# A change to a kernel

A Trainium2 kernel in Tile for eight cores. Each change is traced through the code before it is run; then its result is given, and at the end why.

## The inputs

From the reference program:

~~~python
D_MODEL = 1024
BATCH = 1
SEQ = 256
DEPTH = 2
D_MIX = D_MODEL
HG_HEADS = 4
HG_DK = 128
HG_DV = 128
HG_W = HG_HEADS * HG_DV
HG_CHUNK = 64
NSA_HEADS = 8
NSA_KV_HEADS = 2
NSA_DH = 64
NSA_G = NSA_HEADS // NSA_KV_HEADS
NSA_W = NSA_HEADS * NSA_DH
KV_W = NSA_KV_HEADS * NSA_DH
CMP_BLOCK = 32
CMP_STRIDE = 16
CMP_HIDDEN = 128
SLC_BLOCK = 64
SLC_TOPK = 16
SLC_Q_BLOCK = 64
WINDOW = 512
Q_BLOCK = 128
FORCE_SCORE = 1e4
ROPE_THETA = 500000.0
ROPE_DIM = NSA_DH // 4
PLE_DIM = 256
RMS_EPS = 1e-6
IN_SPLITS = (HG_W,) * 5 + (NSA_W,) + (KV_W,) * 6 + (3 * NSA_HEADS, NSA_W)
IN_COLS = 5 * HG_W + NSA_W + 6 * KV_W + 3 * NSA_HEADS + NSA_W
kernel_name = "hymba_hgrn2_nsa_trunk"
_drawn_inputs = setup_float32
def setup_float32(seed: int = 0) -> dict:
    key = jax.random.key(0)
    ks = jax.random.split(key, 16)
    n = jax.random.normal
    f32 = jnp.float32
    return {
        "x": n(ks[0], (BATCH, SEQ, D_MODEL), f32),
        "p": n(ks[1], (DEPTH, BATCH, SEQ, PLE_DIM), f32),
        "norm_g": 1.0 + 0.05 * n(ks[2], (DEPTH, D_MODEL), f32),
        "w_in": n(ks[3], (DEPTH, D_MODEL, IN_COLS), f32) * D_MODEL ** -0.5,
        "hgrn_lb": 0.5 * n(ks[4], (DEPTH, HG_HEADS * HG_DK), f32),
        "hgrn_onorm_g": 1.0 + 0.05 * n(ks[5], (DEPTH, HG_DV), f32),
        "nsa_qnorm_g": 1.0 + 0.05 * n(ks[6], (DEPTH, NSA_DH), f32),
        "nsa_knorm_g": 1.0 + 0.05 * n(ks[7], (DEPTH, 3, NSA_DH), f32),
        "cmp_pe": 0.1 * n(ks[8], (DEPTH, 2, CMP_BLOCK, NSA_DH), f32),
        "cmp_w1": n(ks[9], (DEPTH, 2, CMP_BLOCK * NSA_DH, CMP_HIDDEN), f32) * (CMP_BLOCK * NSA_DH) ** -0.5,
        "cmp_w2": n(ks[10], (DEPTH, 2, CMP_HIDDEN, NSA_DH), f32) * CMP_HIDDEN ** -0.5,
        "w_out": n(ks[11], (DEPTH, D_MIX, D_MODEL), f32) * (0.5 * D_MIX ** -0.5),
        "ple_norm_g": 1.0 + 0.05 * n(ks[12], (DEPTH, D_MODEL), f32),
        "w_pg": n(ks[13], (DEPTH, D_MODEL, D_MODEL), f32) * D_MODEL ** -0.5,
        "w_pp": n(ks[14], (DEPTH, PLE_DIM, D_MODEL), f32) * (0.5 * PLE_DIM ** -0.5),
    }
def setup_float32(seed=0):
    import zlib
    import numpy as np
    out = dict(_drawn_inputs(seed))
    spreads = {}
    factors = {'norm_g': 3.066,
     'hgrn_onorm_g': 7.117,
     'nsa_qnorm_g': 8.0,
     'nsa_knorm_g': 8.0,
     'cmp_pe': 7.868,
     'ple_norm_g': 24.582}
    for name, (base, spread) in spreads.items():
        noise = np.random.default_rng([zlib.crc32(name.encode()), seed]).standard_normal(out[name].shape)
        drawn = base * np.exp(spread * noise) if base else spread * noise
        out[name] = __import__('jax').numpy.asarray(drawn.astype(out[name].dtype))
    for name, factor in factors.items():
        out[name] = (out[name] * factor).astype(out[name].dtype)
    return out
def setup_inputs():
    return {k: jnp.asarray(v).astype(jnp.bfloat16) for k, v in setup_float32(0).items()}
~~~

## The kernel

This version passes the check below. Parts that the changes do not touch are left out, as marked.

~~~python
import numpy as np
import concourse.bass as bass
from concourse import mybir
F32, BF, F16 = mybir.dt.float32, mybir.dt.bfloat16, mybir.dt.float16
AF = mybir.ActivationFunctionType
OP = mybir.AluOpType
AX = mybir.AxisListType
EPS = 1e-6
G8 = [list(range(8))]
ALL = ("core_a", "core_b", "hbm")
LEV = (1, 2, 4, 8, 16, 32)
def input_shard_spec():
    return {"p": (None, None, ALL, None)}
def bc(ap, axis, n):
    a = ap.unsqueeze(axis)
    s = list(a.shape)
    s[axis] = n
    return a.to_broadcast(s)
def custom(ap, off, dims):
    return bass.AP(tensor=ap.tensor, offset=ap.offset + off, ap=[list(ap.ap[0])] + [list(d) for d in dims])
def tables():
    i = np.arange(128)
    ident = np.eye(128, dtype=np.float32)
    lev = [ident]
    s = i[:, None]
    for h in LEV:
        j = np.arange(64)
        t = ((j // h) * 2 * h + h + j % h)[None, :]
        lev.append(((s // (2 * h) == t // (2 * h)) & ((s // h) % 2 == 0)).astype(np.float32))
    h16 = np.concatenate([ident] + lev + [-ident], 1).astype(np.float16)
    tri = np.where(i[None, :] <= i[:, None], 0.0, -1e30).astype(np.float32)
    neg1 = np.concatenate([np.zeros((128, 128), np.float32), tri], 1)
    c = np.arange(16)
    q = np.arange(256)
    ok = (16 * c[None, :] + 31 <= q[:, None]) & (c[None, :] < 15)
    cn = np.where(ok, 0.0, -1e30).astype(np.float32)
    cneg = cn.reshape(2, 128, 16).transpose(1, 0, 2).reshape(128, 32)
    cnegT = np.zeros((128, 256), np.float32)
    cnegT[0:16] = cn.T
    b16 = np.concatenate([ident, neg1, tri.T, cneg, cnegT], 1).astype(mybir.dt.np(BF))
    pos = np.arange(256, dtype=np.float32)
    inv = (np.float32(500000.0) ** (-np.arange(0, 16, 2, dtype=np.float32) / np.float32(16))).astype(np.float32)
    ang = (pos[:, None] * inv[None, :]).astype(np.float32)
    co, si = np.cos(ang), np.sin(ang)
    C = np.concatenate([co, co], 1).reshape(2, 128, 16).transpose(1, 0, 2)
    S = np.concatenate([-si, si], 1).reshape(2, 128, 16).transpose(1, 0, 2)
    blk = (i[:, None] % 32 == i[None, :] % 32).astype(np.float32)
    f32 = np.concatenate([blk, C.reshape(128, 32), S.reshape(128, 32)], 1).astype(np.float32)
    return b16, h16, f32
def kernel(tc, ins, outs):
    nc = tc.nc
    V, A, P, T, SP = nc.vector, nc.scalar, nc.gpsimd, nc.tensor, nc.sync
    b16, h16, f32 = tables()
    tb = nc.inline_tensor(b16, name="tab_b")
    th = nc.inline_tensor(h16, name="tab_h")
    tf = nc.inline_tensor(f32, name="tab_f")
    with tc.sbuf_pool(name="sb", bufs=1) as sb, tc.psum_pool(name="ps", bufs=1) as ps, tc.manual_schedule():
        cnt = [0]
        def S(shape, dt=F32, tag=None):
            cnt[0] += 1
            return sb.tile(list(shape), dt, name=f"s{cnt[0]}", tag=tag or f"s{cnt[0]}")
        def B(i, shape=(128, 512), dt=F32):
            cnt[0] += 1
            return ps.tile(list(shape), dt, name=f"p{cnt[0]}", tag=f"b{i}")
        def mm(out, l, r, st=True, sp=True, tp=None):
            kw = {} if tp is None else {"tile_position": tp}
            return T.matmul(out, lhsT=l, rhs=r, start=st, stop=sp, skip_group_check=True, **kw)
        xs = S([128, 2, 1024], BF)
        X = ins["x"][0].rearrange("(t p) d -> p t d", p=128)
        SP.dma_start(out=xs[:, 0, :], in_=X[:, 0, :])
        A.dma_start(out=xs[:, 1, :], in_=X[:, 1, :])
        var = S([128, 2], F32)
        V.memset(var[:], 1.0)
        A.activation(var[:, 0:1], var[:, 1:2], AF.Square)
        mhalf = S([128, 2], F32)
        P.memset(mhalf[:], -0.5)
        pdm = S([128, 1], F32)
        P.memset(pdm[:], 1.0)
        P.tensor_tensor(pdm[:], pdm[:], mhalf[:, 0:1], OP.pow)
        ch = S([128, 768], F16)
        A.dma_start(out=ch[:], in_=th[:, :])
        idh, m0, nidh = ch[:, 0:128], ch[:, 128:256], ch[:, 640:768]
        masks = ch[:, 256:640].rearrange("p (l t) -> p l t", l=6)
        rows = S([36, 128], BF)
        A.dma_start(out=rows[0:16, :], in_=ins["norm_g"][:, :].rearrange("l (k p) -> (l k) p", p=128))
        A.dma_start(out=rows[16:32, :], in_=ins["ple_norm_g"][:, :].rearrange("l (k p) -> (l k) p", p=128))
        cb = S([128, 800], BF)
        A.dma_start(out=cb[:], in_=tb[:, :])
        cf = S([128, 192], F32)
        A.dma_start(out=cf[:], in_=tf[:, :])
        blk = cf[:, 0:128]
        ropC = cf[:, 128:160].rearrange("p (t c) -> p t c", t=2)
        ropS = cf[:, 160:192].rearrange("p (t c) -> p t c", t=2)
        P.dma_start(out=rows[32:34, :], in_=ins["hgrn_onorm_g"][:, :])
        gq = S([128, 2, 64], BF)
        P.dma_start(out=gq[:], in_=ins["nsa_qnorm_g"][:, :].unsqueeze(0).to_broadcast([128, 2, 64]))
        gk = S([128, 2, 192], BF)
        P.dma_start(out=gk[:], in_=ins["nsa_knorm_g"][:, :, :].rearrange("l b d -> l (b d)").unsqueeze(0).to_broadcast([128, 2, 192]))
        pe_s = S([128, 64], BF)
        P.dma_start(out=pe_s[:], in_=ins["cmp_pe"][:, :, :, :].rearrange("l k t d -> (l k t) d"))
        cw2 = S([128, 4, 64], BF)
        P.dma_start(out=cw2[:], in_=ins["cmp_w2"][:, :, :, :].rearrange("l k h d -> h (l k) d"))
        idb, neg1, triT = cb[:, 0:128], cb[:, 128:384], cb[:, 384:512]
        tri = cb[:, 256:384]
        cneg = cb[:, 512:544].rearrange("p (t c) -> p t c", t=2)
        cnegT = cb[0:16, 544:800]
# ... lines 107 to 117 left out
        def lin(h0, n0, per):
            return nc.s_assert_within(h0 + isN * (n0 - h0) + base + (rN if per == 128 else r2N) * per, 0, 4376 - per)
# ... lines 120 to 122 left out
        def ldma(dst, src):
            SP.dma_start(out=dst, in_=src)
            pend.append(dst)
            if len(pend) > 3:
                SP.keepalive_nop([SP.lower_ap(pend[-4])])
        of = {}
        def load_w(l):
            W = ins["w_in"][l].rearrange("(k p) n -> p k n", p=128)
            def ld(o, n, src):
                ldma(wts[l][:, :, o:o + n], W[:, :, bass.ds(src, n)])
            for j in range(2):
                ld(128 + 64 * j, 64, ko[j])
            if not of:
                of["q"] = SP.snap(lin(0, 2560, 128))
            ld(0, 128, of["q"])
            if "v" not in of:
                of["v"] = [SP.snap(lin(1024 + 64 * j, 3456 + 256 * j, 64)) for j in range(2)]
            for j in range(2):
                ld(256 + 64 * j, 64, of["v"][j])
            ldma(wts[l][:, :, 384:408], W[:, :, 3840:3864])
            if l == 0:
                SP.dma_start(out=lbr[:], in_=ins["hgrn_lb"][:, bass.ds(r * 128, 128)])
                of["c"] = [SP.snap(lin(1536 + 64 * j, 3072 + 128 * j, 64)) for j in range(2)]
                of["z"] = SP.snap(lin(2048, 3864, 128))
            for j in range(2):
                ld(408 + 64 * j, 64, of["c"][j])
            load_cw1(l)
            ld(536, 128, of["z"])
        cw1 = [S([128, 32, 128], BF) for _ in range(2)]
        wo = [S([128, 1024], BF) for _ in range(2)]
        wg = [S([128, 8, 1024], BF) for _ in range(2)]
        wp = [S([128, 2, 1024], BF) for _ in range(2)]
        def load_cw1(l):
            for kv in range(2):
                W = ins["cmp_w1"][l, kv].rearrange("(t d) h -> d t h", d=64)
                for q in range(2):
                    ldma(cw1[l][kv * 64:kv * 64 + 64, 16 * q:16 * q + 16], W[:, 16 * q:16 * q + 16])
        def load_big(dst, src, nk):
            W = src.rearrange("(k p) n -> p k n", p=128)
            for k in range(nk):
                ldma(dst[:, k, :], W[:, k, :])
# ... lines 164 to 168 left out
        SP.dma_start(out=psb[:], in_=ins["p"][:, 0].rearrange("l t e -> t l e"))
# ... lines 170 to 178 left out
        ones1 = S([128, 1], F32)
        o128 = S([128, 1], BF)
        KT = S([128, 2, 2, 256], F16)
        kcB = S([128, 2, 16], F16)
        VC = S([16, 65], F16)
        Vv = S([128, 2, 2, 65], F16)
        KC = [S([128, 288], F16) for _ in range(2)]
        def warm(n, bank=7):
            j = B(bank, (128, 512))
            for _ in range(n):
                mm(j[:], ch[:, 0:128], ch[:, 0:512])
        dx = S([128, 2, 128], F16)
        hg0 = S([128, 8, 8, 32], F16)
        gcol = S([128, 34], F32)
        pt = B(6, (128, 34), BF)
        V.memset(oneh[:], 1.0)
        V.memset(epsc[:], EPS)
        V.memset(ones1[:], 1.0)
        V.memset(o128[:], 1.0 / 128)
        V.memset(KT[:], 0.0)
        V.memset(kcB[:], 0.0)
        V.memset(VC[:], 1.0)
        V.memset(Vv[:], 1.0)
        pidr = nc.partition_id()
        vn = V.snap(V.partition_id() % 4 * 2)
        warm(3)
        xT = [[B(2 * t + i, (128, 4, 128)) for i in range(2)] for t in range(2)]
        vare = S([128, 2], F32)
        for t in range(2):
            V.tensor_scalar(vare[:, t:t + 1], var[:, t:t + 1], EPS, None, OP.add)
            P.tensor_tensor(vare[:, t:t + 1], vare[:, t:t + 1], mhalf[:, 0:1], OP.pow)
            V.tensor_scalar(dx[:, t, :], idh, vare[:, t:t + 1], None, OP.mult)
            if t == 0:
                T.transpose(pt[:], rows[0:34, :], idb[0:34, 0:34])
                V.tensor_copy(gcol[:], pt[:])
            for k in range(8):
                mm(xT[t][k // 4][:, k % 4, :], xs[:, t, k * 128:k * 128 + 128], dx[:, t, :])
        for t in range(2):
            V.tensor_tensor(hg0[:, 0:4, 4 * t:4 * t + 4, :].rearrange("p k r c -> p k (r c)"), xT[t][0][:], bc(gcol[:, 0:4], 2, 128), OP.mult)
            for k in range(4, 8):
                A.activation(hg0[:, k, 4 * t:4 * t + 4, :].rearrange("p r c -> p (r c)"), xT[t][1][:, k - 4, :], AF.Copy, scale=gcol[:, k:k + 1])
        def setup_late():
            pl = B(6, (128, 2), BF)
            T.transpose(pl[:], lbr[:], idb[0:2, 0:2])
            lbt = S([128, 2], F32)
            V.tensor_copy(lbt[:], pl[:])
            lbc = S([128, 4], F32)
            P.memset(lbc[:, 0:2], 0.5)
            dl = S([128, 1], F32)
            P.tensor_tensor(dl[:], lbt[:, 1:2], lbt[:, 0:1], OP.subtract)
            A.activation(dl[:], dl[:], AF.Tanh, scale=0.5)
            P.tensor_scalar(lbc[:, 3:4], dl[:], -0.25, 0.25, OP.mult, OP.add)
            P.tensor_scalar(lbc[:, 2:3], lbc[:, 3:4], -1.0, 1.0, OP.mult, OP.add)
            nb = S([128, 2], F32)
            P.tensor_scalar(nb[:, 0:1], lbc[:, 1:2], -1.0, None, OP.mult)
            P.tensor_scalar(nb[:, 1:2], lbc[:, 3:4], -1.0, None, OP.mult)
            return lbc, nb
        Gv = S([128, 2, 4, 64], F32)
# ... lines 237 to 249 left out
        def odd(ap, h):
            return ap.rearrange("p (b two c) -> p b two c", two=2, c=h)[:, :, 1, :]
        def hgrn(l, hg, yT):
            w = wts[l]
            def hk(k):
                return hg[:, k].rearrange("p r c -> p (r c)")
            def ht(k, t):
                return hg[:, k, 4 * t:4 * t + 4].rearrange("p r c -> p (r c)")
# ... lines 258 to 266 left out
            QK = S([128, 2, 256], F16, "hqk")
# ... lines 268 to 281 left out
            def vproj(t):
                for k in range(8):
                    mm(vp[:, t, :], ht(k, t), w[:, k, 256:384], k == 0, k == 7)
            gz = B(5, (128, 2, 256))
            fill = [(j, k) for j in (1, 0) for k in range(8)]
            def gzproj(n):
                for _ in range(n):
                    if fill:
                        j, k = fill.pop(0)
                        mm(gz[:, j, :], w[:, k, 408 + j * 128:536 + j * 128], hk(k), k == 0, k == 7)
# ... lines 292 to 295 left out
            def gmat(i, n=64):
                return B(2 + i % 2, (128, 2, n))
            def update(h):
                nb_ = 256 // (2 * h)
                dst = custom(QK[:], h, [[256 - h, 2], [2 * h, nb_], [1, h]])
                mul = custom(tot[:], offs[h], [[1, 2], [2, nb_], [0, h]])
                V.tensor_tensor(dst, dst, mul, OP.mult)
            def G(i, h):
                g = gmat(i)
                for t in range(2):
                    mm(g[:, t, :].rearrange("p (b c) -> p b c", c=h), QK[:, 1, t * 128:t * 128 + 128], odd(QK[:, 0, t * 128:t * 128 + 128], h))
                return g
            oT = B(6, (128, 256))
            def PV(i, h):
                for t in range(2):
                    mm(odd(oT[:, t * 128:t * 128 + 128], h), v[:, t, :], gm[:, i, t, :].rearrange("p (b c) -> p b c", c=h), False, False)
            vproj(0)
            g0 = gmat(0, 128)
            g = G(1, 1)
            for t in range(2):
                mm(g0[:, t, :], QK[:, 1, t * 128:t * 128 + 128], q0[:, t * 128:t * 128 + 128])
            vproj(1)
            A.activation(v[:], vp[:], AF.Copy)
            update(1)
            V.tensor_tensor(gm0[:], g0[:], bc(m0, 1, 2), OP.mult)
            z16 = S([128, 256], F32, "hz")
            tz = S([128, 2, 256], F32, "htz")
# ... lines 323 to 363 left out
            for t in range(2):
                V.tensor_scalar(dg[:, t, :], idh, ro[:, t:t + 1], None, OP.mult)
            vr = B(3, (128, 256))
            mm(vr[:], oneh[:], dg[:].rearrange("p t q -> p (t q)"))
            V.tensor_tensor(yT[:].rearrange("p s t -> p (s t)"), y1[:], vr[:], OP.mult)
        def nsa(l, hg, yT):
            w = wts[l]
            def hk(k):
                return hg[:, k].rearrange("p r c -> p (r c)")
            def ht(k, t):
                return hg[:, k, 4 * t:4 * t + 4].rearrange("p r c -> p (r c)")
            sqd = S([128, 1], F32, "nsqd")
            A.activation(sqd[:], epsc[:], AF.Sqrt)
            tk = [B(t, (128, 408)) for t in range(2)]
            cz = B(2, (128, 256))
            hh_ = [B(6, (128, 17)), B(7, (128, 17))]
            usq = S([128, 2, 4, 64], F32, "nusq")
            ss = S([128, 2, 4], F32, "nss")
            rs = S([128, 2, 4], F32, "nrs")
            UG = S([128, 2, 4, 64], F16, "nug")
            N16 = S([128, 2, 2, 64], F16, "nn16")
            t1 = S([128, 2, 4, 16], F32, "nt1")
            t2 = S([128, 2, 4, 16], F32, "nt2")
            NR = S([128, 2, 6, 64], F16, "nNR")
            QT = S([128, 2, 256], F16, "nqt")
            gt = S([128, 2, 6], F32, "ngt")
            def proj(t):
                for k in range(8):
                    mm(tk[t][:], ht(k, t), w[:, k, 0:408], k == 0, k == 7)
            def stat(t, ev=False):
                A.activation(usq[:, t].rearrange("p v d -> p (v d)"), tk[t][:, 0:256], AF.Square, scale=0.125)
                V.tensor_tensor(UG[:, t], tk[t][:, 0:256].rearrange("p (v d) -> p v d", v=4), Gv[:, l], OP.mult)
                V.tensor_reduce(ss[:, t], usq[:, t], AX.X, OP.add)
                swp = custom(UG[:, t], 8, [[64, 4], [-8, 2], [1, 8]])
                P.tensor_tensor(t2[:, t].rearrange("p v (a b) -> p v a b", a=2), swp,
                                bc(ropS[:, t, :].rearrange("p (a b) -> p a b", a=2), 1, 4), OP.mult)
                V.tensor_tensor(t1[:, t], UG[:, t, :, 0:16], bc(ropC[:, t, :], 1, 4), OP.mult)
                V.tensor_copy(N16[:, t], UG[:, t, 0:2, :])
                if ev:
                    A.activation(KT[0:64, :, 0, 0:128], kT[0][0][0:64], AF.Copy)
                    A.activation(KT[64:128, :, 1, 0:128], kT[0][0][64:128], AF.Copy)
                A.activation(ss[:, t], ss[:, t], AF.Sqrt, bias=epsc[:])
                V.tensor_tensor(UG[:, t, :, 0:16], t1[:, t], t2[:, t], OP.add)
                V.reciprocal(rs[:, t], ss[:, t])
                V.tensor_tensor(NR[:, t, 2:6], UG[:, t], bc(rs[:, t], 2, 64), OP.mult)
                V.tensor_tensor(NR[:, t, 0:2], N16[:, t], bc(rs[:, t, 0:2], 2, 64), OP.mult)
            def vgate(t):
                A.activation(Vv[:, t, :, 0:64], tk[t][:, 256:384].rearrange("p (b d) -> p b d", b=2), AF.Copy)
                V.tensor_copy(gt[:, t].rearrange("p (b h) -> p b h", b=3), tk[t][:, 384:408].rearrange("p (b e) -> p b e", b=3)[:, :, bass.ds(vn, 2)])
            kT, qT = [None] * 2, [None] * 2
            def trans(t):
                kk = B(4, (128, 2, 128)) if t == 0 else None
                kT[t] = [kk, kk] if t == 0 else [B(2, (128, 2, 128)), B(3, (128, 2, 128))]
                qT[t] = B(5 - t, (128, 2, 128))
                for hh in range(2):
                    for b in range(2):
                        mm(kT[t][hh][hh * 64:hh * 64 + 64, b, :], NR[:, t, 4 + b, :], idh, tp=(0, hh * 64))
                mm(qT[t][:, 0, :], NR[:, t, 2:4, :].rearrange("p v d -> p (v d)"), idh)
                mm(qT[t][:, 1, :], NR[:, t, 0:2, :].rearrange("p v d -> p (v d)"), idh)
            def conv(a, b):
                for j in range(a, b):
                    for kv in range(2):
                        sl = slice(kv * 64, kv * 64 + 64)
                        mm(hh_[kv][:], cw1[l][sl, j, :], KC[l][sl, j:j + 257:16], j == 0, j == 31)
            proj(0)
            for k in range(8):
                mm(cz[:], w[:, k, 408:536], hk(k), k == 0, k == 7)
            proj(1)
            stat(0)
            A.activation(KC[l][:, 0:256], cz[:], AF.Copy)
            vgate(0)
            trans(0)
            if l:
                conv(0, 32)
            stat(1, True)
            dmy = S([128, 1], F32, "ndmy")
            A.activation(dmy[:], epsc[:], AF.Tanh)
            trans(1)
            cb2 = S([128, 2], F32, "ncb")
            ub = S([128, 2, 15], F32, "nub")
            ut = S([128, 2, 15], F32, "nut")
            hs = S([128, 2, 15], F16, "nhs")
            ksq = S([16, 64], F32, "nksq")
            kss = S([16, 1], F32, "nkss")
            kcn = S([16, 64], F16, "nkcn")
            kpt = []
            def cmp1():
                for kv in range(2):
                    V.tensor_copy(cb2[:, kv:kv + 1], hh_[kv][:, 16:17])
                for kv in range(2):
                    V.tensor_scalar(ub[:, kv, :], hh_[kv][:, 0:15], cb2[:, kv:kv + 1], None, OP.add)
                A.activation(ut[:], ub[:], AF.Tanh, scale=0.5)
                V.scalar_tensor_tensor(hs[:], ut[:], 1.0, ub[:], OP.add, OP.mult)
            def cmp2():
                kp = B(7, (16, 128))
                for kv in range(2):
                    mm(kp[0:15, kv * 64:kv * 64 + 64], hs[:, kv, :], cw2[:, 2 * l + kv, :])
                A.activation(ksq[0:15], kp[0:15, 0:64], AF.Square, scale=1.0 / 16, accum_out=kss[0:15])
                V.tensor_scalar(kss[0:15], kss[0:15], EPS, None, OP.add)
                P.tensor_tensor(kss[0:15], kss[0:15], mhalf[0:15, 0:1], OP.pow)
                A.activation(VC[0:15, 0:64], kp[0:15, 64:128], AF.Copy, scale=0.5)
                kpt.append(kp)
            def cmp3():
                V.scalar_tensor_tensor(kcn[0:15], kpt[0][0:15, 0:64], kss[0:15], gkc[0:15, l, :], OP.mult, OP.mult)
                kcT = B(7, (128, 16))
                for hh in range(2):
                    mm(kcT[hh * 64:hh * 64 + 64, 0:15], kcn[0:15], idh[0:15, 0:15], tp=(0, hh * 64))
                for hh in range(2):
                    sl = slice(hh * 64, hh * 64 + 64)
                    V.tensor_copy(kcB[sl, hh, 0:15], kcT[sl, 0:15])
            mc = S([128, 2, 2], F32, "nmc")
            dC = S([128, 2, 2, 128], F16, "ndC")
            PTC = S([16, 2, 256], F16, "nPTC")
            def cmp4():
                Sc = B(7, (128, 2, 2, 16))
                for t in range(2):
                    mm(Sc[:, t], idb, bc(cneg[:, t], 1, 2), True, False)
                    mm(Sc[:, t], QT[:, 1, t * 128:t * 128 + 128], kcB[:], False, True)
                V.tensor_reduce(mc[:], Sc[:], AX.X, OP.max)
                V.tensor_scalar(mc[:], mc[:], -60000.0, -1.0, OP.max, OP.mult)
                for hh in range(2):
                    V.tensor_scalar(dC[:, 0, hh, :], idh, mc[:, 0, hh:hh + 1], None, OP.mult)
                    A.activation(dC[:, 1, hh, :], idh, AF.Copy, scale=mc[:, 1, hh:hh + 1])
            def cmp5():
                ScT = B(6, (16, 2, 256))
                mm(ScT[:], idb[0:16, 0:16], bc(cnegT, 1, 2), True, False)
                for hh in range(2):
                    mm(ScT[:, hh, :], kcB[:, hh, :], QT[:, 1, :], False, False)
                for t in range(2):
                    mm(ScT[:, :, t * 128:t * 128 + 128], oneh[:, 0:16], dC[:, t], False, t == 1)
                A.activation(PTC[:], ScT[:], AF.Exp)
            A.activation(QT[:, :, 0:128], qT[0][:], AF.Copy)
            V.tensor_copy(KT[0:64, :, 0, 128:256], kT[1][0][0:64])
            A.activation(QT[:, :, 128:256], qT[1][:], AF.Copy)
            V.tensor_copy(KT[64:128, :, 1, 128:256], kT[1][1][64:128])
            if l:
                cmp1()
            S0 = B(5, (128, 4, 128))
            mm(S0[:], idb, bc(tri, 1, 4), True, False)
            for b in range(2):
                mm(S0[:, 2 * b:2 * b + 2, :], QT[:, 0, 0:128], KT[:, b, :, 0:128], False, b == 1)
            S1 = [B(b, (128, 2, 256)) for b in range(2)]
            for b in range(2):
                mm(S1[b][:], idb, bc(neg1, 1, 2), True, False)
                mm(S1[b][:], QT[:, 0, 128:256], KT[:, b], False, True)
            ST = [B(2, (128, 4, 128)), B(3, (128, 4, 128)), B(4, (128, 4, 128))]
            for i, (kt, qt) in enumerate(((0, 0), (0, 1), (1, 1))):
                if kt == qt:
                    mm(ST[i][:], idb, bc(triT, 1, 4), True, False)
                for j in range(4):
                    mm(ST[i][:, j, :], KT[:, j // 2, j % 2, kt * 128:kt * 128 + 128], QT[:, 0, qt * 128:qt * 128 + 128], kt != qt and j == 0, False)
            vgate(1)
            if l:
                cmp2()
            if not l:
                conv(0, 32)
            mx = S([128, 2, 4], F32, "nmx")
            dN = S([128, 2, 4, 128], F16, "ndN")
            V.tensor_reduce(mx[:, 0, :], S0[:], AX.X, OP.max)
            for j in range(4):
                A.activation(dN[:, 0, j, :], nidh, AF.Copy, scale=mx[:, 0, j:j + 1])
            if l:
                cmp3()
            for b in range(2):
                V.tensor_reduce(mx[:, 1, 2 * b:2 * b + 2], S1[b][:], AX.X, OP.max)
            for j in range(4):
                V.tensor_scalar(dN[:, 1, j, :], nidh, mx[:, 1, j:j + 1], None, OP.mult)
            PT = [S([128, 4, 128], F16, f"nPT{i}") for i in range(3)]
            def expo(i):
                mm(ST[i][:], oneh[:], dN[:, 1 if i else 0], False, True)
                A.activation(PT[i][:], ST[i][:], AF.Exp)
            expo(0)
            nz = B(0, (128, 256))
            for k in range(8):
                mm(nz[:], w[:, k, 536:664], hk(k), k == 0, k == 7)
            if l:
                cmp4()
            expo(1)
            expo(2)
            om = [B(5, (128, 4, 65)), B(1, (128, 4, 65))]
            for t in range(2):
                for j in range(4):
                    mm(om[t][:, j, :], PT[t][:, j, :], Vv[:, 0, j // 2, :], j == 0, t == 0)
            for j in range(4):
                mm(om[1][:, j, :], PT[2][:, j, :], Vv[:, 1, j // 2, :], False, True)
            if l:
                cmp5()
            A.activation(gt[:], gt[:], AF.Tanh, scale=0.5)
            tz = S([128, 256], F32, "ntz")
            zz = S([128, 256], F32, "nzz")
            A.activation(tz[:], nz[:], AF.Tanh, scale=0.5)
            V.tensor_scalar(gt[:], gt[:], 1.0, None, OP.add)
            if not l:
                cmp1()
                cmp2()
            den = S([128, 2, 4], F32, "nden")
            ow = S([128, 2, 4, 64], F16, "now")
            yps = B(2, (128, 256))
            for t in range(2):
                sl = slice(t * 128, t * 128 + 128)
                V.reciprocal(den[:, t], om[t][:, :, 64])
                V.tensor_tensor(den[:, t], gt[:, t, 2:6], den[:, t], OP.mult)
                V.tensor_tensor(ow[:, t], om[t][:, :, 0:64], bc(den[:, t], 2, 64), OP.mult)
                if t == 0 and not l:
                    cmp3()
                    cmp4()
                    cmp5()
            V.scalar_tensor_tensor(zz[:], tz[:], 1.0, nz[:], OP.add, OP.mult)
            for t in range(2):
                sl = slice(t * 128, t * 128 + 128)
                for b in range(2):
                    mm(yps[:, sl], ow[:, t, 2 * b:2 * b + 2, :].rearrange("p h d -> p (h d)"), idh, t == 0 and b == 0, False)
            oc = B(3, (128, 2, 2, 65))
            for t in range(2):
                sl = slice(t * 128, t * 128 + 128)
                for hh in range(2):
                    mm(oc[:, t, hh, :], PTC[:, hh, sl], VC[:], t == 0 and hh == 0, True)
            dcm = S([128, 2, 2], F32, "ndcm")
            owc = S([128, 2, 2, 64], F16, "nowc")
            V.tensor_scalar(dcm[:], oc[:, :, :, 64], 1e-30, None, OP.max)
            V.reciprocal(dcm[:], dcm[:])
            V.tensor_tensor(dcm[:], gt[:, :, 0:2], dcm[:], OP.mult)
            for t in range(2):
                sl = slice(t * 128, t * 128 + 128)
# ... lines 588 to 592 left out
        def exchange(dst, src, pattern, **kw):
            with tc.collective(replica_groups=G8, shared_outs=[dst], sems=1) as cc:
                (s,) = cc.sems
                n = cc.remote_dma_broadcast_einops(dst, src, remote_sem=s, **{kw.get("kind", "repeat"): pattern})
                cc.wait_inc(s, n, acquire=[dst])
        def ctile(j):
            return slice(32 * j, 32 * j + 32)
        def colmm(bank, lhs, rhs, n):
            o = B(bank, (128, 256))
            for k in range(n):
                for j in range(4):
                    mm(o[ctile(j), :], lhs(k), rhs(k, j), k == 0, k == n - 1, tp=(0, 32 * j))
            return o
        def var_of(x, scale):
            vs = S([128, 1], F32)
            A.activation(junk[:, 0:256], x, AF.Square, scale=1.0 / 32, accum_out=vs[:])
            q = B(3, (128, 1))
            mm(q[:], blk, vs[:])
            v_ = S([128, 1], F32)
            V.tensor_scalar(v_[:], q[:], EPS, scale, OP.add, OP.mult if scale else OP.bypass)
            P.tensor_tensor(v_[:], v_[:], mhalf[:, 0:1], OP.pow)
            return v_
        def gains(o):
            return gcol[:, o:o + 8].rearrange("p (g f) -> p f g", f=2).unsqueeze(3).to_broadcast([128, 2, 4, 32])
        hg = hg0
        hres = xo
        for l in range(2):
# ... lines 620 to 625 left out
            for c4 in range(4):
# ... lines 627 to 630 left out
                if c4 % 2:
                    A.activation(hpart[:, 2 * c4:2 * c4 + 2, :], pb[:], AF.Copy)
                else:
                    V.tensor_copy(hpart[:, 2 * c4:2 * c4 + 2, :], pb[:])
            hrec = S([128, 8, 256], F16)
            exchange(hrec[:], hpart[:], "R p S f -> S p R f", kind="rearrange")
            dmt = S([128, 1], F32)
            A.activation(dmt[:], epsc[:], AF.Tanh)
            ppt = B(4, (128, 2, 32), BF)
            for e in range(2):
                T.transpose(ppt[:, e, :], psb[:, l, e * 128:e * 128 + 128], idb[0:32, 0:32])
            pT = S([128, 2, 32], BF)
            V.tensor_copy(pT[:], ppt[:])
            pq = colmm(5, lambda k: pT[:, k, :], lambda k, j: wp[l][:, k, 256 * j:256 * j + 256], 2)
            pph = S([128, 256], F32)
            A.activation(pph[:], pq[:], AF.Copy, scale=0.5)
            hpp = S([128, 256], F32)
            P.tensor_tensor(hpp[:], pph[:], hres[:], OP.add)
            warm(8)
            po = B(0, (128, 256))
            for k in range(8):
                mm(po[:], idh, hrec[:, k, :], k == 0, k == 7)
            h16 = S([128, 256], F16)
            V.tensor_tensor(h16[:], po[:], hres[:], OP.add)
            eT = B(1, (128, 2, 128), F16)
            for f in range(2):
                T.transpose(eT[:, f, :], h16[:, f * 128:f * 128 + 128], idh)
            hT = S([128, 2, 4, 32], F16)
            V.tensor_tensor(hT[:], eT[:].rearrange("p f (g c) -> p f g c", g=4), gains(16 + 8 * l), OP.mult)
            hp = S([128, 256], F32)
            V.tensor_tensor(hp[:], po[:], hpp[:], OP.add)
            rh = var_of(h16[:], 4.0)
            pg = colmm(2, lambda k: hT[:, k % 2, k // 2, :], lambda k, j: wg[l][:, k, 256 * j:256 * j + 256], 8)
            gg = S([128, 256], F32)
            A.activation(gg[:], pg[:], AF.Tanh, scale=rh[:])
            V.tensor_tensor(gg[:], gg[:], pph[:], OP.mult)
            if l == 0:
                h2 = S([128, 256], F16)
                V.tensor_tensor(h2[:], gg[:], hp[:], OP.add)
                rn = var_of(h2[:], None)
                h2f = S([128, 256], F32)
                P.tensor_tensor(h2f[:], gg[:], hp[:], OP.add)
                hres = h2f
                dn = S([128, 128], F16)
                V.tensor_scalar(dn[:], idh, rn[:], None, OP.mult)
                e2 = B(1, (128, 2, 128))
                for f in range(2):
                    mm(e2[:, f, :], h2[:, f * 128:f * 128 + 128], dn[:])
                hn = S([128, 4, 2, 32], F16)
                V.tensor_tensor(hn[:].rearrange("p g f c -> p f g c"), e2[:].rearrange("p f (g c) -> p f g c", g=4), gains(8), OP.mult)
                hg = S([128, 8, 8, 32], F16)
                warm(16)
                exchange(hg[:], hn[:].rearrange("p g f c -> p (g f) c"), "R p k c -> S p k R c")
            else:
                of = S([128, 256], BF)
                V.tensor_tensor(of[:], gg[:], hp[:], OP.add)
                fin = S([128, 8, 256], BF)
                exchange(fin[:], of[:], "R p f -> S p R f")
                for j in range(4):
                    eng = SP if j % 2 == 0 else A
                    eng.dma_start(out=outs[0][0].rearrange("(r t) d -> t r d", t=32)[:, :, 256 * j:256 * j + 256], in_=fin[ctile(j)])
~~~

## The check

Each version is built for the chip and then run in the instruction-level simulator with its race detector on. The run must end, and the outputs must be finite and agree with the reference within bounds. A version can fail by a data race, a semaphore race, a deadlock, NaN or inf, wrong values, a read of memory that it has not written, or a refusal by the build. The simulator fills memory that was never written with NaN and refuses most reads of bytes that still belong to an earlier tile. Tile gives a tile its slot at its first write; tiles of one tag take their slots in the order in which the code first writes them, while other ready work may be reordered; a deadlock over slots is found when the kernel is built.

## Change 1, to the kernel above

~~~diff
--- before.py
+++ after.py
@@ -27,7 +27,7 @@
         j = np.arange(64)
         t = ((j // h) * 2 * h + h + j % h)[None, :]
         lev.append(((s // (2 * h) == t // (2 * h)) & ((s // h) % 2 == 0)).astype(np.float32))
-    h16 = np.concatenate([ident] + lev + [-ident], 1).astype(np.float16)
+    h16 = np.concatenate([ident, -ident] + lev, 1).astype(np.float16)
     tri = np.where(i[None, :] <= i[:, None], 0.0, -1e30).astype(np.float32)
     neg1 = np.concatenate([np.zeros((128, 128), np.float32), tri], 1)
     c = np.arange(16)
@@ -78,14 +78,14 @@
         P.memset(pdm[:], 1.0)
         P.tensor_tensor(pdm[:], pdm[:], mhalf[:, 0:1], OP.pow)
         ch = S([128, 768], F16)
-        A.dma_start(out=ch[:], in_=th[:, :])
-        idh, m0, nidh = ch[:, 0:128], ch[:, 128:256], ch[:, 640:768]
-        masks = ch[:, 256:640].rearrange("p (l t) -> p l t", l=6)
+        A.dma_start(out=ch[:, 0:256], in_=th[:, 0:256])
+        idh, nidh, m0 = ch[:, 0:128], ch[:, 128:256], ch[:, 256:384]
+        masks = ch[:, 384:768].rearrange("p (l t) -> p l t", l=6)
         rows = S([36, 128], BF)
         A.dma_start(out=rows[0:16, :], in_=ins["norm_g"][:, :].rearrange("l (k p) -> (l k) p", p=128))
         A.dma_start(out=rows[16:32, :], in_=ins["ple_norm_g"][:, :].rearrange("l (k p) -> (l k) p", p=128))
         cb = S([128, 800], BF)
-        A.dma_start(out=cb[:], in_=tb[:, :])
+        A.dma_start(out=cb[:, 0:128], in_=tb[:, 0:128])
         cf = S([128, 192], F32)
         A.dma_start(out=cf[:], in_=tf[:, :])
         blk = cf[:, 0:128]
@@ -142,6 +142,8 @@
             ldma(wts[l][:, :, 384:408], W[:, :, 3840:3864])
             if l == 0:
                 SP.dma_start(out=lbr[:], in_=ins["hgrn_lb"][:, bass.ds(r * 128, 128)])
+                SP.dma_start(out=ch[:, 256:768], in_=th[:, 256:768])
+                SP.dma_start(out=cb[:, 128:800], in_=tb[:, 128:800])
                 of["c"] = [SP.snap(lin(1536 + 64 * j, 3072 + 128 * j, 64)) for j in range(2)]
                 of["z"] = SP.snap(lin(2048, 3864, 128))
             for j in range(2):
@@ -183,14 +185,14 @@
         VC = S([16, 65], F16)
         Vv = S([128, 2, 2, 65], F16)
         KC = [S([128, 288], F16) for _ in range(2)]
-        def warm(n, bank=7):
-            j = B(bank, (128, 512))
+        jb = B(6, (128, 512))
+        def warm(n, w=256):
             for _ in range(n):
-                mm(j[:], ch[:, 0:128], ch[:, 0:512])
+                mm(jb[:, 0:w], ch[:, 0:128], ch[:, 0:w])
         dx = S([128, 2, 128], F16)
         hg0 = S([128, 8, 8, 32], F16)
         gcol = S([128, 34], F32)
-        pt = B(6, (128, 34), BF)
+        pt = B(7, (128, 34), BF)
         V.memset(oneh[:], 1.0)
         V.memset(epsc[:], EPS)
         V.memset(ones1[:], 1.0)
@@ -201,7 +203,7 @@
         V.memset(Vv[:], 1.0)
         pidr = nc.partition_id()
         vn = V.snap(V.partition_id() % 4 * 2)
-        warm(3)
+        warm(6)
         xT = [[B(2 * t + i, (128, 4, 128)) for i in range(2)] for t in range(2)]
         vare = S([128, 2], F32)
         for t in range(2):
@@ -218,7 +220,7 @@
             for k in range(4, 8):
                 A.activation(hg0[:, k, 4 * t:4 * t + 4, :].rearrange("p r c -> p (r c)"), xT[t][1][:, k - 4, :], AF.Copy, scale=gcol[:, k:k + 1])
         def setup_late():
-            pl = B(6, (128, 2), BF)
+            pl = B(5, (128, 2), BF)
             T.transpose(pl[:], lbr[:], idb[0:2, 0:2])
             lbt = S([128, 2], F32)
             V.tensor_copy(lbt[:], pl[:])
@@ -305,7 +307,7 @@
                 for t in range(2):
                     mm(g[:, t, :].rearrange("p (b c) -> p b c", c=h), QK[:, 1, t * 128:t * 128 + 128], odd(QK[:, 0, t * 128:t * 128 + 128], h))
                 return g
-            oT = B(6, (128, 256))
+            oT = B(7, (128, 256))
             def PV(i, h):
                 for t in range(2):
                     mm(odd(oT[:, t * 128:t * 128 + 128], h), v[:, t, :], gm[:, i, t, :].rearrange("p (b c) -> p b c", c=h), False, False)
@@ -376,7 +378,7 @@
             A.activation(sqd[:], epsc[:], AF.Sqrt)
             tk = [B(t, (128, 408)) for t in range(2)]
             cz = B(2, (128, 256))
-            hh_ = [B(6, (128, 17)), B(7, (128, 17))]
+            hh_ = [B(3, (128, 17)), B(7, (128, 17))]
             usq = S([128, 2, 4, 64], F32, "nusq")
             ss = S([128, 2, 4], F32, "nss")
             rs = S([128, 2, 4], F32, "nrs")
@@ -402,6 +404,7 @@
                 if ev:
                     A.activation(KT[0:64, :, 0, 0:128], kT[0][0][0:64], AF.Copy)
                     A.activation(KT[64:128, :, 1, 0:128], kT[0][0][64:128], AF.Copy)
+                    A.activation(QT[:, :, 0:128], qT[0][:], AF.Copy)
                 A.activation(ss[:, t], ss[:, t], AF.Sqrt, bias=epsc[:])
                 V.tensor_tensor(UG[:, t, :, 0:16], t1[:, t], t2[:, t], OP.add)
                 V.reciprocal(rs[:, t], ss[:, t])
@@ -412,8 +415,8 @@
                 V.tensor_copy(gt[:, t].rearrange("p (b h) -> p b h", b=3), tk[t][:, 384:408].rearrange("p (b e) -> p b e", b=3)[:, :, bass.ds(vn, 2)])
             kT, qT = [None] * 2, [None] * 2
             def trans(t):
-                kk = B(4, (128, 2, 128)) if t == 0 else None
-                kT[t] = [kk, kk] if t == 0 else [B(2, (128, 2, 128)), B(3, (128, 2, 128))]
+                kk = B(4 - 2 * t, (128, 2, 128))
+                kT[t] = [kk, kk]
                 qT[t] = B(5 - t, (128, 2, 128))
                 for hh in range(2):
                     for b in range(2):
@@ -432,9 +435,10 @@
             stat(0)
             A.activation(KC[l][:, 0:256], cz[:], AF.Copy)
             vgate(0)
+            warm(4)
             trans(0)
-            if l:
-                conv(0, 32)
+            conv(0, 32)
+            warm(4)
             stat(1, True)
             dmy = S([128, 1], F32, "ndmy")
             A.activation(dmy[:], epsc[:], AF.Tanh)
@@ -453,18 +457,21 @@
                 for kv in range(2):
                     V.tensor_scalar(ub[:, kv, :], hh_[kv][:, 0:15], cb2[:, kv:kv + 1], None, OP.add)
                 A.activation(ut[:], ub[:], AF.Tanh, scale=0.5)
-                V.scalar_tensor_tensor(hs[:], ut[:], 1.0, ub[:], OP.add, OP.mult)
             def cmp2():
                 kp = B(7, (16, 128))
                 for kv in range(2):
                     mm(kp[0:15, kv * 64:kv * 64 + 64], hs[:, kv, :], cw2[:, 2 * l + kv, :])
+                kpt.append(kp)
+            def cmp2b():
+                kp = kpt[0]
                 A.activation(ksq[0:15], kp[0:15, 0:64], AF.Square, scale=1.0 / 16, accum_out=kss[0:15])
+                A.activation(VC[0:15, 0:64], kp[0:15, 64:128], AF.Copy, scale=0.5)
+            def cmp2c():
                 V.tensor_scalar(kss[0:15], kss[0:15], EPS, None, OP.add)
                 P.tensor_tensor(kss[0:15], kss[0:15], mhalf[0:15, 0:1], OP.pow)
-                A.activation(VC[0:15, 0:64], kp[0:15, 64:128], AF.Copy, scale=0.5)
-                kpt.append(kp)
             def cmp3():
                 V.scalar_tensor_tensor(kcn[0:15], kpt[0][0:15, 0:64], kss[0:15], gkc[0:15, l, :], OP.mult, OP.mult)
+            def cmp3b():
                 kcT = B(7, (128, 16))
                 for hh in range(2):
                     mm(kcT[hh * 64:hh * 64 + 64, 0:15], kcn[0:15], idh[0:15, 0:15], tp=(0, hh * 64))
@@ -484,78 +491,79 @@
                 for hh in range(2):
                     V.tensor_scalar(dC[:, 0, hh, :], idh, mc[:, 0, hh:hh + 1], None, OP.mult)
                     A.activation(dC[:, 1, hh, :], idh, AF.Copy, scale=mc[:, 1, hh:hh + 1])
-            def cmp5():
-                ScT = B(6, (16, 2, 256))
+            sct = []
+            def cmp5a():
+                ScT = B(1, (16, 2, 256))
                 mm(ScT[:], idb[0:16, 0:16], bc(cnegT, 1, 2), True, False)
                 for hh in range(2):
                     mm(ScT[:, hh, :], kcB[:, hh, :], QT[:, 1, :], False, False)
+                sct.append(ScT)
+            def cmp5b():
+                ScT = sct[0]
                 for t in range(2):
                     mm(ScT[:, :, t * 128:t * 128 + 128], oneh[:, 0:16], dC[:, t], False, t == 1)
                 A.activation(PTC[:], ScT[:], AF.Exp)
-            A.activation(QT[:, :, 0:128], qT[0][:], AF.Copy)
+            cmp1()
+            A.activation(QT[:, :, 128:256], qT[1][:], AF.Copy)
             V.tensor_copy(KT[0:64, :, 0, 128:256], kT[1][0][0:64])
-            A.activation(QT[:, :, 128:256], qT[1][:], AF.Copy)
             V.tensor_copy(KT[64:128, :, 1, 128:256], kT[1][1][64:128])
-            if l:
-                cmp1()
+            V.scalar_tensor_tensor(hs[:], ut[:], 1.0, ub[:], OP.add, OP.mult)
             S0 = B(5, (128, 4, 128))
             mm(S0[:], idb, bc(tri, 1, 4), True, False)
-            for b in range(2):
-                mm(S0[:, 2 * b:2 * b + 2, :], QT[:, 0, 0:128], KT[:, b, :, 0:128], False, b == 1)
             S1 = [B(b, (128, 2, 256)) for b in range(2)]
             for b in range(2):
                 mm(S1[b][:], idb, bc(neg1, 1, 2), True, False)
+            for b in range(2):
+                mm(S0[:, 2 * b:2 * b + 2, :], QT[:, 0, 0:128], KT[:, b, :, 0:128], False, b == 1)
+            for b in range(2):
                 mm(S1[b][:], QT[:, 0, 128:256], KT[:, b], False, True)
+            cmp2()
             ST = [B(2, (128, 4, 128)), B(3, (128, 4, 128)), B(4, (128, 4, 128))]
             for i, (kt, qt) in enumerate(((0, 0), (0, 1), (1, 1))):
                 if kt == qt:
                     mm(ST[i][:], idb, bc(triT, 1, 4), True, False)
                 for j in range(4):
                     mm(ST[i][:, j, :], KT[:, j // 2, j % 2, kt * 128:kt * 128 + 128], QT[:, 0, qt * 128:qt * 128 + 128], kt != qt and j == 0, False)
-            vgate(1)
-            if l:
-                cmp2()
-            if not l:
-                conv(0, 32)
             mx = S([128, 2, 4], F32, "nmx")
             dN = S([128, 2, 4, 128], F16, "ndN")
             V.tensor_reduce(mx[:, 0, :], S0[:], AX.X, OP.max)
+            cmp2b()
             for j in range(4):
                 A.activation(dN[:, 0, j, :], nidh, AF.Copy, scale=mx[:, 0, j:j + 1])
-            if l:
-                cmp3()
-            for b in range(2):
-                V.tensor_reduce(mx[:, 1, 2 * b:2 * b + 2], S1[b][:], AX.X, OP.max)
+            V.tensor_reduce(mx[:, 1, 0:2], S1[0][:], AX.X, OP.max)
+            cmp2c()
+            V.tensor_reduce(mx[:, 1, 2:4], S1[1][:], AX.X, OP.max)
             for j in range(4):
                 V.tensor_scalar(dN[:, 1, j, :], nidh, mx[:, 1, j:j + 1], None, OP.mult)
             PT = [S([128, 4, 128], F16, f"nPT{i}") for i in range(3)]
             def expo(i):
                 mm(ST[i][:], oneh[:], dN[:, 1 if i else 0], False, True)
                 A.activation(PT[i][:], ST[i][:], AF.Exp)
+            nz = B(0, (128, 256))
+            warm(3)
             expo(0)
-            nz = B(0, (128, 256))
+            vgate(1)
             for k in range(8):
                 mm(nz[:], w[:, k, 536:664], hk(k), k == 0, k == 7)
-            if l:
-                cmp4()
+            cmp3()
+            cmp3b()
             expo(1)
             expo(2)
-            om = [B(5, (128, 4, 65)), B(1, (128, 4, 65))]
-            for t in range(2):
-                for j in range(4):
-                    mm(om[t][:, j, :], PT[t][:, j, :], Vv[:, 0, j // 2, :], j == 0, t == 0)
+            om = [B(5, (128, 4, 65)), B(4, (128, 4, 65))]
+            for j in range(4):
+                mm(om[0][:, j, :], PT[0][:, j, :], Vv[:, 0, j // 2, :], j == 0, True)
+            cmp4()
+            cmp5a()
+            for j in range(4):
+                mm(om[1][:, j, :], PT[1][:, j, :], Vv[:, 0, j // 2, :], j == 0, False)
             for j in range(4):
                 mm(om[1][:, j, :], PT[2][:, j, :], Vv[:, 1, j // 2, :], False, True)
-            if l:
-                cmp5()
-            A.activation(gt[:], gt[:], AF.Tanh, scale=0.5)
+            cmp5b()
             tz = S([128, 256], F32, "ntz")
             zz = S([128, 256], F32, "nzz")
+            A.activation(gt[:], gt[:], AF.Tanh, scale=0.5)
             A.activation(tz[:], nz[:], AF.Tanh, scale=0.5)
             V.tensor_scalar(gt[:], gt[:], 1.0, None, OP.add)
-            if not l:
-                cmp1()
-                cmp2()
             den = S([128, 2, 4], F32, "nden")
             ow = S([128, 2, 4, 64], F16, "now")
             yps = B(2, (128, 256))
@@ -564,10 +572,6 @@
                 V.reciprocal(den[:, t], om[t][:, :, 64])
                 V.tensor_tensor(den[:, t], gt[:, t, 2:6], den[:, t], OP.mult)
                 V.tensor_tensor(ow[:, t], om[t][:, :, 0:64], bc(den[:, t], 2, 64), OP.mult)
-                if t == 0 and not l:
-                    cmp3()
-                    cmp4()
-                    cmp5()
             V.scalar_tensor_tensor(zz[:], tz[:], 1.0, nz[:], OP.add, OP.mult)
             for t in range(2):
                 sl = slice(t * 128, t * 128 + 128)
@@ -646,7 +650,7 @@
             A.activation(pph[:], pq[:], AF.Copy, scale=0.5)
             hpp = S([128, 256], F32)
             P.tensor_tensor(hpp[:], pph[:], hres[:], OP.add)
-            warm(8)
+            warm(7, 512)
             po = B(0, (128, 256))
             for k in range(8):
                 mm(po[:], idh, hrec[:, k, :], k == 0, k == 7)
@@ -667,19 +671,21 @@
             if l == 0:
                 h2 = S([128, 256], F16)
                 V.tensor_tensor(h2[:], gg[:], hp[:], OP.add)
+                warm(5, 512)
                 rn = var_of(h2[:], None)
                 h2f = S([128, 256], F32)
                 P.tensor_tensor(h2f[:], gg[:], hp[:], OP.add)
                 hres = h2f
                 dn = S([128, 128], F16)
                 V.tensor_scalar(dn[:], idh, rn[:], None, OP.mult)
+                warm(3, 512)
                 e2 = B(1, (128, 2, 128))
                 for f in range(2):
                     mm(e2[:, f, :], h2[:, f * 128:f * 128 + 128], dn[:])
                 hn = S([128, 4, 2, 32], F16)
                 V.tensor_tensor(hn[:].rearrange("p g f c -> p f g c"), e2[:].rearrange("p f (g c) -> p f g c", g=4), gains(8), OP.mult)
                 hg = S([128, 8, 8, 32], F16)
-                warm(16)
+                warm(7, 512)
                 exchange(hg[:], hn[:].rearrange("p g f c -> p (g f) c"), "R p k c -> S p k R c")
             else:
                 of = S([128, 256], BF)
~~~

### Trace

1. Hunks in order.
- `h16` becomes ident, -ident, then the level tables. The `ch` views `idh, nidh, m0, masks` move to match. `ch` and `cb` are each loaded in two parts, the second parts on SP inside `load_w(0)`.
- `warm` writes one tile `jb` in tag b6. `pt` moves b6→b7, `pl` b6→b5, `oT` b6→b7, `hh_[0]` b6→b3.
- The first `QT` copy goes into `stat(1, True)`. `kT[1]` becomes one tile in b2. `conv` runs before `stat(1)` for both layers.
- The compression steps are split and reordered. `ScT` moves b6→b1, `om[1]` b1→b4.
- The S1 opening matmuls move ahead of the S0 products. `vgate(1)` moves from before the maxima to after `expo(0)`.
- Warm calls change in count and width.

2. Do the table columns agree? The seven tables of `lev` take 7·128 only if each were 128 wide, but the six level masks are 64 wide: ident 128, -ident 128, ident 128, 6·64 = 384, total 768. The views 0:128, 128:256, 256:384 and 384:768 match exactly. For `cb`, 0:128 plus 128:800 covers all 800 columns. Printed early readers use `idb`, `idh` and `ch[:, 0:256]` only, all in the first parts. The call of `load_w(0)` is in lines left out, so its place is not settled here.

3. Does `jb` hold b6 against another tile? It takes its slot at `warm(6)` and its last write is in a later layer, so any other b6 tile first written in between would wait for that. Every printed `B(6, ...)` has been moved: `pt`, `pl`, `oT`, `hh_[0]`, `ScT`. The parts left out of hgrn and of the layer loop are unchanged by the diff and cannot be judged. Each warm matmul starts afresh with width 256 or 512; 512 fp32 is exactly one 2 KiB bank. Closed on the printed lines.

4. `kT[1]` in one bank: `mm(kT[t][hh][hh * 64:hh * 64 + 64, b, :], ..., tp=(0, hh * 64))`. hh=0 fills partitions 0–63, hh=1 fills 64–127. Both use row tile 0 with different column tiles, and `first_mm` clears bits, not data. Nothing accumulates, so the second b leaves the first b's values. The copies read 0:64 and 64:128 respectively. Right values.

5. Banks in the early attention part. `cz` (b2) is read by the `KC` copy before `trans(1)` writes b2. `kT[0]` (b4) is read in `stat(1, True)` before `qT[1]` takes b4. `qT[0]` (b5) is read there too, before S0 takes b5. `hh_[0]` (b3) is read by `cmp1` before `ST[1]` takes b3. The two conv row tiles, kv=0 on rows 0–63 and kv=1 on 64–127, write b3 and b7, so no shared bank between row tiles.

6. Chain in b7: `hh_[1]`, `kp`, `kcT`, `Sc`. `cmp1` reads `hh_[1]` before `cmp2` writes `kp`; `cmp2b` and `cmp3` read `kp` before `cmp3b` writes `kcT`; the `kcB` copies precede `Sc`. `hs` is written by the `scalar_tensor_tensor` before `cmp2`. No cycle here.

7. Tag b1: `tk[1]`, then `S1[1]`, then `ScT`. `tk[1]` is read by `stat(1)` and by `vgate(1)`, whose lines are `A.activation(Vv[:, t, :, 0:64], tk[t][:, 256:384]...)` and `V.tensor_copy(gt[:, t]..., tk[t][:, 384:408]...)`. `S1[1]` is first written by `mm(S1[b][:], idb, bc(neg1, 1, 2), True, False)` with b=1. With one slot, this matmul needs both `vgate(1)` reads to be done. Who holds those reads back now?

8. The order before the change: `vgate(1)` also stood after the S1 matmuls in the code. But on ScalarE only the QT copies (and `cmp1` for l=1) stood between `trans(1)` and it, and on VectorE the KT copies. None of these needs S1 or anything TensorE does after S1, so TensorE waited a little and the slot came free. That is why the passing version ends.

9. The order after the change, per engine from that point:
- TensorE: S0 opener, S1[0] opener, S1[1] opener, S0 products, S1 products, `cmp2`, ST, `warm(3)`, the `expo(0)` matmul.
- ScalarE: QT copy, `cmp2b` reading `kp`, four `dN[:, 0]` copies, `PT[0]` Exp, then the `Vv` copy of `vgate(1)`.
- VectorE: KT copies, `hs`, S0 maximum, S1[0] maximum, `cmp2c`, S1[1] maximum, `dN[:, 1]`, then the `gt` copy of `vgate(1)`.

10. Follow the waits. The S1[1] opener waits for the `Vv` copy. That copy stands behind `cmp2b`, which needs `kp` from `cmp2`, which stands on TensorE behind the S1[1] opener. VectorE closes a second circle: its `gt` copy stands behind the S0 maximum, which needs the S0 products, now behind the S1[1] opener, and also behind a maximum of S1[1] itself. The Trainium skill's PSUM page says that ScalarE and VectorE queues are strict FIFO and that matmuls start and complete in program order, so the chip cannot step round either circle once the orders are fixed.

11. Could the scheduler lift `vgate(1)` out? Its operands are ready early, so a free reordering would break the circle. The body is under `tc.manual_schedule()`, which points to the written order per engine being kept. This is the one doubt. Both layers contain the pattern, so l=0 would already meet it.

12. Remaining places. `nz` in b0 follows the S1[0] maximum, and `tk[0]` was fully read by `vgate(0)`. `om[1]` in b4 is first written after `expo(2)` has read `ST[2]`. Its j=0 start clears the bank once, then PT[1] and PT[2] accumulate on distinct columns. `ScT` in b1 follows the S1[1] maximum; its opener covers 512 columns. `pl` shares b5 with `gz`, and the call of `setup_late` is left out, so that order stays open.

13. Weighing: value and bank checks close on the printed lines. The fault expected first is the slot of tag b1: `S1[1]` waits for `tk[1]`, whose last readers in `vgate(1)` are now queued behind results that need `S1[1]`. It holds on every schedule that keeps the written engine order. The forecast is a deadlock over slots, found at build, with the possibility of reordering as the remaining chance of a pass.

Verdict before the run: it deadlocks (chance of passing: 20 in 100).

### Result

The version deadlocked.

~~~text
concourse.bass_interp.DeadlockException: Deadlock detected!
Tile p122_779 (needed by I-781, InstMatmult from kernel.py::67) is waiting for a slot of tag 'b1' of pool 'ps' (bufs=1); all of that tag's slots are held by p91_601.
If the tiles on a line above must be live at the same time, raise bufs= for their tag or give some of them another tag.
Core 0, ins I-782, InstMatmult from kernel.py::67 deadlocked waiting for instruction I-781, InstMatmult from kernel.py::67 to start in instruction I-782
Core 0, ins I-783, InstMatmult from kernel.py::67 deadlocked waiting for instruction I-782, InstMatmult from kernel.py::67 to start in instruction I-783
~~~

## Trying a fix

Step 10 found it. `p122` is `S1[1]`; `p91`, 31 tiles earlier, is `tk[1]`, and I-781 is the S1[1] opener. `vgate(1)`, moved after `expo(0)`, set it off. Its reads must precede every TensorE-dependent one, so it goes before `S0`; the opener order stays.

~~~diff
--- before.py
+++ after.py
@@ -509,4 +509,5 @@
             V.tensor_copy(KT[64:128, :, 1, 128:256], kT[1][1][64:128])
             V.scalar_tensor_tensor(hs[:], ut[:], 1.0, ub[:], OP.add, OP.mult)
+            vgate(1)
             S0 = B(5, (128, 4, 128))
             mm(S0[:], idb, bc(tri, 1, 4), True, False)
@@ -543,5 +544,4 @@
             warm(3)
             expo(0)
-            vgate(1)
             for k in range(8):
                 mm(nz[:], w[:, k, 536:664], hk(k), k == 0, k == 7)
~~~

Before `S0`, the two reads of `tk[1]` follow only work fed by the projections, `conv` and `trans(1)`, so tag b1 comes free without `S1[1]`. No tile or byte is added. The later b0, b4, b5 and b7 handovers close on the printed lines. What remains is hidden behind this fault: the place of `setup_late` against `gz` in b5, any left-out tile of b6 against `jb`, and the place of `load_w(0)`. Chance of passing: 82 in 100.

The patched version passed the check.

The run confirms the cure; the patched version was not run on a chip. It undoes one line, the late place of `vgate(1)`, and gives up reading `tk[1]` after `expo(0)`. "Its reads must precede every TensorE-dependent one" is too wide: the `KT` copies and `hs`, also fed by TensorE, stay ahead; only reads needing I-781 or later matmuls matter. The forecast's "only" omits `trans(0)`. No second place needs mending.

## Why change 1 failed

The deciding rule comes from the code and the message: a tag with `bufs=1` passes on only after its old tile's last reads, so under `tc.manual_schedule()`, which keeps the written order per engine, no such read may stand, on its own engine, behind work that needs the new tile or anything that the engine writing that tile does after its first write. In the original kernel `vgate(1)` stood after the S1 matmuls yet ahead of the maxima, and nothing before it on ScalarE or VectorE needed `S1[1]` or a later matmul.

On a chip. The build stops while the instructions are being ordered, so no program exists and nothing reaches a chip.

The trace in hindsight. Step 8 leaves `cmp1`'s VectorE instructions for l=1 out of its list; they need nothing of `S1` either. Where step 12 speaks of distinct columns in `om[1]`, these are distinct per head `j`; for one `j`, `PT[1]` and `PT[2]` add into the same columns. Steps 7, 9 and 10 decided it, and they hold.

The result settles the doubt in step 11: no reordering lifted `vgate(1)` ahead of the cycle. Steps 2, 3 and 12 left places open on left-out lines: the call of `load_w(0)`, other b6 tiles, and `pl` sharing b5 with `gz`. The patched version keeps all three as the change left them, so none fails this check; a simulator pass says nothing more of them.

To carry over. When a read-out of a PSUM tile is moved later in a manually scheduled kernel with one slot per tag, find the next tile of that tag and check that nothing ahead of the read on its engine needs that tile or later work of the engine that writes it.
